# Moving the HGRN2 rounds one projection slot earlier and giving their normalisation a slot of its own before the attention ticks

A Trainium2 kernel in raw Bass, reviewed for correctness before it was run.

## The reference

~~~python
import math
import jax, jax.numpy as jnp
from jax import lax
import numpy as np
D_MODEL = 1024
BATCH = 1
SEQ = 512
DEPTH = 1
HEAD_DIM = 64
A_HEADS = 6
A_PATTERNS = ((128, 1), (512, 4), (2048, 16))
A_BLOCK = 128
B_HEADS = 4
B_KEY_DIM = 128
B_VAL_DIM = 64
B_CHUNK = 64
C_HEADS = 6
C_BLOCK = 256
C_TOPK = 3
C_QCHUNK = 32
N_BUCKETS = 32
MAX_DISTANCE = 2048
D_FF = 2816
CONV_WIDTH = 3
PLE_DIM = 256
EPS = 1e-6
NEG_BIG = -1e30
A_WIDTH = A_HEADS * HEAD_DIM
B_QK_WIDTH = B_HEADS * B_KEY_DIM
B_V_WIDTH = B_HEADS * B_VAL_DIM
C_WIDTH = C_HEADS * HEAD_DIM
MIX_WIDTH = A_WIDTH + B_V_WIDTH + C_WIDTH
IN_SPLIT_SIZES = (A_WIDTH, A_WIDTH, A_WIDTH, B_QK_WIDTH, B_QK_WIDTH, B_V_WIDTH, B_V_WIDTH, C_WIDTH, C_WIDTH, C_WIDTH)
IN_WIDTH = sum(IN_SPLIT_SIZES)
kernel_name = 'hybrid_dilated_hgrn2_moba_convffn'
def rms_norm(x, g):
    xf = x.astype(jnp.float32)
    y = xf * lax.rsqrt(jnp.mean(xf * xf, axis=-1, keepdims=True) + EPS)
    return (y * g.astype(jnp.float32)).astype(x.dtype)
def rel_bucket(dist):
    max_exact = N_BUCKETS // 2
    d = jnp.maximum(dist, 0)
    df = jnp.maximum(d, max_exact).astype(jnp.float32)
    large = max_exact + (jnp.log(df / max_exact) / math.log(MAX_DISTANCE / max_exact)
                         * (N_BUCKETS - max_exact)).astype(jnp.int32)
    large = jnp.minimum(large, N_BUCKETS - 1)
    return jnp.where(d < max_exact, d, large)
def dilated_branch(q, k, v, bias_table, window, dilation):
    Bsz, T, H, E = q.shape
    span = dilation * A_BLOCK
    Tp = -(-T // span) * span
    nb = Tp // span
    def to_blocks(a):
        a = jnp.pad(a, ((0, 0), (0, Tp - T), (0, 0), (0, 0)))
        a = a.reshape(Bsz, Tp // dilation, dilation, H, E).transpose(0, 2, 1, 3, 4)
        return a.reshape(Bsz, dilation, nb, A_BLOCK, H, E)
    def with_prev(a):
        prev = jnp.pad(a[:, :, :-1], ((0, 0), (0, 0), (1, 0), (0, 0), (0, 0), (0, 0)))
        return jnp.concatenate([prev, a], axis=3)
    qs = to_blocks(q)
    kk = with_prev(to_blocks(k))
    vv = with_prev(to_blocks(v))
    max_step = window // dilation
    qi = jnp.arange(A_BLOCK)[:, None]
    kj = jnp.arange(2 * A_BLOCK)[None, :]
    delta = qi + A_BLOCK - kj
    band = (delta >= 0) & (delta <= max_step)
    blk = jnp.arange(nb)[:, None, None]
    valid = band[None] & ((blk > 0) | (kj[None] >= A_BLOCK))
    bias = bias_table[:, rel_bucket(delta * dilation)]
    s = jnp.einsum('brnqhe,brnkhe->brnhqk', qs, kk) * (E ** -0.5) + bias
    s = jnp.where(valid[:, None], s, NEG_BIG)
    m = lax.stop_gradient(jnp.max(s, axis=-1, keepdims=True))
    pexp = jnp.exp(s - m)
    den = jnp.sum(pexp, axis=-1, keepdims=True)
    o = jnp.einsum('brnhqk,brnkhe->brnqhe', pexp / den, vv)
    lse = (m + jnp.log(den))[..., 0].transpose(0, 1, 2, 4, 3)
    def from_blocks(a):
        a = a.reshape((Bsz, dilation, nb * A_BLOCK) + a.shape[4:])
        a = jnp.swapaxes(a, 1, 2).reshape((Bsz, Tp) + a.shape[3:])
        return a[:, :T]
    return from_blocks(o), from_blocks(lse)
def dilated_attention(q, k, v, bias_table):
    outs, lses = [], []
    for window, dilation in A_PATTERNS:
        o, lse = dilated_branch(q, k, v, bias_table, window, dilation)
        outs.append(o)
        lses.append(lse)
    w = jax.nn.softmax(jnp.stack(lses, axis=0), axis=0)
    return jnp.einsum('gbth,gbthe->bthe', w, jnp.stack(outs, axis=0))
def hgrn2(q, z, i, g, lb, gnorm):
    Bsz, T, H, K = q.shape
    V = i.shape[-1]
    lb = lb.reshape(H, K)
    q = jax.nn.silu(q)
    sig = jax.nn.sigmoid(z)
    f = lb + (1.0 - lb) * sig
    log_f = jnp.log(jnp.maximum(f, 1e-30))
    kin = (1.0 - lb) * (1.0 - sig)
    Tp = -(-T // B_CHUNK) * B_CHUNK
    nc = Tp // B_CHUNK
    def chunks(a):
        a = jnp.pad(a, ((0, 0), (0, Tp - T), (0, 0), (0, 0)))
        return a.reshape(Bsz, nc, B_CHUNK, H, a.shape[-1]).transpose(1, 0, 3, 2, 4)
    causal = jnp.tril(jnp.ones((B_CHUNK, B_CHUNK), bool))[:, :, None]
    def step(S, xs):
        qc, kc, vc, gc = xs
        b = jnp.cumsum(gc, axis=2)
        diff = b[:, :, :, None, :] - b[:, :, None, :, :]
        decay = jnp.exp(jnp.where(causal, jnp.minimum(diff, 0.0), NEG_BIG))
        attn = jnp.einsum('bhik,bhjk,bhijk->bhij', qc, kc, decay)
        o = (jnp.einsum('bhij,bhjv->bhiv', attn, vc)
             + jnp.einsum('bhik,bhkv->bhiv', qc * jnp.exp(b), S))
        b_last = b[:, :, -1:, :]
        S = (jnp.exp(b_last[:, :, 0, :, None]) * S
             + jnp.einsum('bhjk,bhjv->bhkv', kc * jnp.exp(b_last - b), vc))
        return S, o
    S0 = jnp.zeros((Bsz, H, K, V), jnp.float32)
    _, o = lax.scan(step, S0, (chunks(q), chunks(kin), chunks(i), chunks(log_f)))
    o = o.transpose(1, 0, 3, 2, 4).reshape(Bsz, Tp, H, V)[:, :T]
    return rms_norm(o, gnorm) * jax.nn.silu(g)
def moba_attention(q, k, v, bias_table):
    Bsz, T, H, E = q.shape
    Tp = -(-T // C_BLOCK) * C_BLOCK
    nb = Tp // C_BLOCK
    topk = min(C_TOPK, nb)
    def heads_first(a):
        return jnp.pad(a, ((0, 0), (0, Tp - T), (0, 0), (0, 0))).transpose(0, 2, 1, 3)
    qh, kh, vh = heads_first(q), heads_first(k), heads_first(v)
    kb = kh.reshape(Bsz, H, nb, C_BLOCK, E)
    vb = vh.reshape(Bsz, H, nb, C_BLOCK, E)
    gate = jnp.einsum('bhte,bhne->bhtn', qh, jnp.mean(kb, axis=3))
    pos = jnp.arange(Tp)
    fully_past = jnp.arange(nb)[None, :] < (pos // C_BLOCK)[:, None]
    gate = jnp.where(fully_past, gate, NEG_BIG)
    gsel, idx = lax.top_k(gate, topk)
    sel_ok = gsel > 0.5 * NEG_BIG
    nq = Tp // C_QCHUNK
    def by_chunk(a):
        return a.reshape(Bsz, H, nq, C_QCHUNK, a.shape[-1]).transpose(2, 0, 1, 3, 4)
    bi = jnp.arange(Bsz)[:, None, None, None]
    hi = jnp.arange(H)[None, :, None, None]
    offs = jnp.arange(C_BLOCK)
    scale = E ** -0.5
    n_sel = topk * C_BLOCK
    def one_chunk(xs):
        qc, ic, okc, start = xs
        qpos = start + jnp.arange(C_QCHUNK)
        ksel = kb[bi, hi, ic]
        vsel = vb[bi, hi, ic]
        kpos = ic[..., None] * C_BLOCK + offs
        s_sel = (jnp.einsum('bhqe,bhqnle->bhqnl', qc, ksel) * scale
                 + bias_table[hi[..., None], rel_bucket(qpos[:, None, None] - kpos)])
        s_sel = jnp.where(okc[..., None], s_sel, NEG_BIG).reshape(Bsz, H, C_QCHUNK, n_sel)
        own = (start // C_BLOCK) * C_BLOCK
        kown = lax.dynamic_slice_in_dim(kh, own, C_BLOCK, axis=2)
        vown = lax.dynamic_slice_in_dim(vh, own, C_BLOCK, axis=2)
        rel = qpos[:, None] - (own + offs)[None, :]
        s_own = jnp.einsum('bhqe,bhle->bhql', qc, kown) * scale + bias_table[:, rel_bucket(rel)]
        s_own = jnp.where(rel >= 0, s_own, NEG_BIG)
        pr = jax.nn.softmax(jnp.concatenate([s_sel, s_own], axis=-1), axis=-1)
        return (jnp.einsum('bhqn,bhqne->bhqe', pr[..., :n_sel], vsel.reshape(Bsz, H, C_QCHUNK, n_sel, E))
                + jnp.einsum('bhql,bhle->bhqe', pr[..., n_sel:], vown))
    o = lax.map(one_chunk, (by_chunk(qh), by_chunk(idx), by_chunk(sel_ok), jnp.arange(nq) * C_QCHUNK))
    return o.transpose(1, 0, 3, 2, 4).reshape(Bsz, Tp, H, E)[:, :T]
def causal_dwconv(u, w, b):
    C = u.shape[-1]
    y = lax.conv_general_dilated(u, w[:, None, :].astype(u.dtype), window_strides=(1,),
                                 padding=((CONV_WIDTH - 1, 0),),
                                 dimension_numbers=('NWC', 'WIO', 'NWC'),
                                 feature_group_count=C)
    return y + b.astype(u.dtype)
def setup_inputs(seed: int = 0) -> dict:
    key = jax.random.key(seed)
    ks = jax.random.split(key, 17)
    f32 = jnp.float32
    def nrm(k, shape, scale):
        return jax.random.normal(k, shape, f32) * scale
    def gain(k, shape):
        return 1.0 + 0.02 * jax.random.normal(k, shape, f32)
    return {
        'x': nrm(ks[0], (BATCH, SEQ, D_MODEL), 1.0),
        'p': nrm(ks[1], (DEPTH, BATCH, SEQ, PLE_DIM), 1.0),
        'rel_bias': nrm(ks[2], (A_HEADS + C_HEADS, N_BUCKETS), 0.5),
        'norm_mix': gain(ks[3], (DEPTH, D_MODEL)),
        'w_in': nrm(ks[4], (DEPTH, D_MODEL, IN_WIDTH), D_MODEL ** -0.5),
        'w_out': nrm(ks[5], (DEPTH, MIX_WIDTH, D_MODEL), MIX_WIDTH ** -0.5),
        'lower_bounds': nrm(ks[6], (DEPTH, B_QK_WIDTH), 0.1),
        'hgrn_gnorm': gain(ks[7], (DEPTH, B_VAL_DIM)),
        'norm_ffn': gain(ks[8], (DEPTH, D_MODEL)),
        'w_up': nrm(ks[9], (DEPTH, D_MODEL, 2 * D_FF), D_MODEL ** -0.5),
        'conv_w': nrm(ks[10], (DEPTH, CONV_WIDTH, 2 * D_FF), CONV_WIDTH ** -0.5),
        'conv_b': nrm(ks[11], (DEPTH, 2 * D_FF), 0.01),
        'w_down': nrm(ks[12], (DEPTH, D_FF, D_MODEL), D_FF ** -0.5),
        'norm_ple': gain(ks[13], (DEPTH, D_MODEL)),
        'w_pe': nrm(ks[14], (DEPTH, PLE_DIM, D_MODEL), PLE_DIM ** -0.5),
        'w_pg': nrm(ks[15], (DEPTH, D_MODEL, D_MODEL), D_MODEL ** -0.5),
        'norm_final': gain(ks[16], (D_MODEL,)),
    }
def reference(x, p, rel_bias, norm_mix, w_in, w_out, lower_bounds, hgrn_gnorm, norm_ffn,
              w_up, conv_w, conv_b, w_down, norm_ple, w_pe, w_pg, norm_final):
    Bsz, T, _ = x.shape
    f32 = jnp.float32
    lb_sm = jax.nn.softmax(lower_bounds.astype(f32), axis=0)
    lb_all = jnp.cumsum(lb_sm, axis=0) - lb_sm[0]
    bias_a = rel_bias[:A_HEADS].astype(f32)
    bias_c = rel_bias[A_HEADS:].astype(f32)
    split_at = [int(s) for s in np.cumsum(IN_SPLIT_SIZES)[:-1]]
    for i in range(DEPTH):
        h = rms_norm(x, norm_mix[i])
        proj = (h @ w_in[i]).astype(f32)
        qa, ka, va, qb, fb, ib, gb, qc, kc, vc = jnp.split(proj, split_at, axis=-1)
        ya = dilated_attention(qa.reshape(Bsz, T, A_HEADS, HEAD_DIM), ka.reshape(Bsz, T, A_HEADS, HEAD_DIM),
                               va.reshape(Bsz, T, A_HEADS, HEAD_DIM), bias_a)
        yb = hgrn2(qb.reshape(Bsz, T, B_HEADS, B_KEY_DIM), fb.reshape(Bsz, T, B_HEADS, B_KEY_DIM),
                   ib.reshape(Bsz, T, B_HEADS, B_VAL_DIM), gb.reshape(Bsz, T, B_HEADS, B_VAL_DIM),
                   lb_all[i], hgrn_gnorm[i].astype(f32))
        yc = moba_attention(qc.reshape(Bsz, T, C_HEADS, HEAD_DIM), kc.reshape(Bsz, T, C_HEADS, HEAD_DIM),
                            vc.reshape(Bsz, T, C_HEADS, HEAD_DIM), bias_c)
        mix = jnp.concatenate([ya.reshape(Bsz, T, A_WIDTH), yb.reshape(Bsz, T, B_V_WIDTH),
                               yc.reshape(Bsz, T, C_WIDTH)], axis=-1).astype(x.dtype)
        x = x + mix @ w_out[i]
        h = rms_norm(x, norm_ffn[i])
        u = causal_dwconv(h @ w_up[i], conv_w[i], conv_b[i])
        ug, uv = jnp.split(u, 2, axis=-1)
        x = x + (jax.nn.silu(ug) * uv) @ w_down[i]
        gate = jax.nn.sigmoid(rms_norm(x, norm_ple[i]) @ w_pg[i])
        x = x + gate * (p[i].astype(x.dtype) @ w_pe[i])
    return rms_norm(x, norm_final)
_drawn_inputs = setup_inputs
def setup_inputs(seed=0):
    import zlib
    import numpy as np
    out = dict(_drawn_inputs(seed))
    spreads = {}
    factors = {'norm_mix': 6.067,
     'hgrn_gnorm': 8.0,
     'norm_ffn': 15.294,
     'conv_b': 29.46,
     'norm_ple': 200.0,
     'norm_final': 23.335,
     'w_pg': 22.928,
     'p': 8.0,
     'w_pe': 8.0}
    for name, (base, spread) in spreads.items():
        noise = np.random.default_rng([zlib.crc32(name.encode()), seed]).standard_normal(out[name].shape)
        drawn = base * np.exp(spread * noise) if base else spread * noise
        out[name] = __import__('jax').numpy.asarray(drawn.astype(out[name].dtype))
    for name, factor in factors.items():
        out[name] = (out[name] * factor).astype(out[name].dtype)
    return out
~~~

## The kernel before

This version passed the check below.

Parts that the change does not touch are left out, as marked.

~~~python
from contextlib import ExitStack
import numpy as np
import concourse.bass as bass
from concourse import mybir
ALU = mybir.AluOpType
ACT = mybir.ActivationFunctionType
F32 = mybir.dt.float32
F32R = mybir.dt.float32r
I32 = mybir.dt.int32
P = 128
SEQ = 512
D = 1024
KT = D // P
TT = SEQ // P
HEAD = 64
FF = 2816
FT = FF // P
PLE = 256
EPS = 1e-6
N_BUCKETS = 32
MAX_DISTANCE = 2048
HEADS = 12
PAIRS = HEADS // 2
B_HEADS = 4
LEVELS = 9
MASKED_LEVELS = 6
HALF_LEVEL = 7
TABLE = SEQ + P
LOG_FLOOR = float(np.log(1e-30))
SCALE = HEAD ** -0.5
NEG_BIG = -1e30
A_Q, A_K, A_V, B_Q, B_Z, B_I, B_G, C_Q, C_K, C_V = 0, 3, 6, 9, 13, 17, 19, 21, 24, 27
UNITS = []
GROUPS = []
def _unit(matrix, k0, nk, c0, nc=P):
    UNITS.append((matrix, k0, nk, c0, nc))
def _group(kind, index):
    GROUPS.append((kind, index, len(UNITS) - 1))
for _h in range(B_HEADS):
    _unit("w_in", 0, KT, (B_Z + _h) * P)
    _group("z", _h)
for _h in range(B_HEADS):
    _unit("w_in", 0, KT, (B_Q + _h) * P)
    _group("bq", _h)
# ... lines 45 to 54 left out
PROJ = len(UNITS)
for _f in range(KT):
    _unit("w_out", 0, KT, _f * P)
    _group("x", KT + _f)
UP = len(UNITS)
for _j in range(FT):
    _unit("w_up", 0, KT, _j * P)
    _group("gate", _j)
    _unit("w_up", 0, KT, FF + _j * P)
    _group("value", _j)
DOWN = len(UNITS)
for _f in range(KT):
    for _k0 in range(0, FT, KT):
        _unit("w_down", _k0, min(KT, FT - _k0), _f * P)
    _group("x", 2 * KT + _f)
PE_UNITS = len(UNITS)
for _c in range(2):
    _unit("w_pe", 0, PLE // P, _c * 512, 512)
PG = len(UNITS)
for _f in range(KT):
    _unit("w_pg", 0, KT, _f * P)
    _group("ple", _f)
N_UNITS = len(UNITS)
UP_PEELED, UP_ROUND = 8, 6
UP_PAIRS = UP_ROUND // 2
UP_ROUNDS = (2 * FT - UP_PEELED) // UP_ROUND
assert UP_PEELED + UP_ROUNDS * UP_ROUND == 2 * FT
RAW = 3
SPLIT = 3
TURN_LAG, VALUE_LAG = 4, 5
PROBS = 5
TURNED = 5
V_UNITS = [g[2] for g in GROUPS if g[0] == "v"]
ROUND_SLOT, ROUND_SLOTS = 9, 9
ROUNDS = 2 * (LEVELS + 1)
def rounds_in(slot):
    return [n for n in range(ROUNDS) if ROUND_SLOT + n * ROUND_SLOTS // ROUNDS == slot]
def fills_of(n):
    return [n] if n // 2 < LEVELS else [2 * n - 2 * LEVELS, 2 * n - 2 * LEVELS + 1]
def kept_after(fill):
    return fill + 1 + min(max(fill - 2 * HALF_LEVEL + 1, 0), 2)
FILLS = 2 * LEVELS + 4
B_OUT_SLOT = ROUND_SLOT + ROUND_SLOTS
STEPS = HEADS * TT
TICKS = STEPS + TURN_LAG
TICK_SLOTS = range(B_OUT_SLOT + 1, B_OUT_SLOT + 1 + TICKS // TT)
def tick_places(slot):
    return {PROJ - 1: (4, 5, 6, 7), PROJ: (1, 3, 4, 6), PROJ + 1: (0, 1, 2, 3)}.get(slot, (1, 3, 5, 7))
LAST_VALUES = 4
def values_place(slot):
    return 2
def ticks_in(slot):
    return [TT * TICK_SLOTS.index(slot) + i for i in range(TT)] if slot in TICK_SLOTS else []
def ticks_before_values(slot):
    here = sum(k <= values_place(slot) for k in tick_places(slot)) if slot in TICK_SLOTS else 0
    return TT * sum(s < slot for s in TICK_SLOTS) + here
def split_late(slot):
    return TICK_SLOTS[0] < slot < PROJ - 1
def head_of(n):
    return 2 * (n // (2 * TT)) + n % 2
def tile_of(n):
    return TT - 1 - n % (2 * TT) // 2
def rel_bucket(d):
    exact = N_BUCKETS // 2
    d = max(d, 0)
    if d < exact:
        return d
    return min(N_BUCKETS - 1, exact + int(np.log(d / exact) / np.log(MAX_DISTANCE / exact) * (N_BUCKETS - exact)))
def shape_constants():
    square = np.concatenate([np.eye(P), np.ones((P, P)), np.kron(np.eye(2), np.ones((HEAD, HEAD))), np.eye(P)[::-1]], 1)
    onehot = np.zeros((N_BUCKETS, TABLE))
    extra = np.full((HEADS, TABLE), NEG_BIG)
    for j in range(TABLE):
        d = SEQ - 1 - j
        onehot[rel_bucket(d), j] = 1
        if d >= 0:
            seen = (d <= 128) + (d % 4 == 0) + (d % 16 == 0)
# ... lines 132 to 145 left out
def build(nc, a, out):
    bias_dram = nc.dram_tensor("bias_table", [HEADS, TABLE], F32, kind="Internal").ap()
    with ExitStack() as ctx:
        def sb(name, shape, dt=F32, stack=ctx):
            return stack.enter_context(nc.sbuf_tensor(name, shape, dt))
        def sem(name):
            return ctx.enter_context(nc.semaphore(name))
# ... lines 153 to 181 left out
        b_kin, b_q = b_kq[:, 0, :, :], b_kq[:, 1, :, :]
        b_att = sb("b_att", [P, B_HEADS, 10 * P], F32, hgrn)
        b_chunk = sb("b_chunk", [P, 2, 2 * TT, HEAD], F32, hgrn)
        b_v = sb("b_v", [P, 2, TT, P], F32, hgrn)
# ... lines 186 to 222 left out
        banks = [ctx.enter_context(nc.psum_tensor(f"bank{i}", [P, 512], F32)) for i in range(8)]
        acc, score, turned, outs = banks[0:2], banks[2:4], banks[4:6], banks[6:8]
        PE_BANK = (2, 3, 6, 7)
        HALF_BANKS = ((banks[3], banks[7]), (banks[4], banks[5]))
# ... lines 227 to 241 left out
        squares_summed, root_chain, root_ready = sem("squares_summed"), sem("root_chain"), sem("root_ready")
        v_turned, v_ready = sem("v_turned"), sem("v_ready")
        z_chain, kin_arg, log_f, g_ready, kin_ready = (sem(s) for s in ("z_chain", "kin_arg", "log_f", "g_ready", "kin_ready"))
        f_ready, tot_ready, corner_zero, k_lo_blank = (sem(s) for s in ("f_ready", "tot_ready", "corner_zero", "k_lo_blank"))
        gate_ready, bq_ready = sem("gate_ready"), sem("bq_ready")
        qk_ready, b_spread = sem("qk_ready"), sem("b_spread")
        b_scored, b_kept, b_out, b_squared = (sem(s) for s in ("b_scored", "b_kept", "b_out", "b_squared"))
# ... lines 249 to 267 left out
        GROUP_OF = {g[2]: i for i, g in enumerate(GROUPS)}
        GROUP_AT = {(g[0], g[1]): i for i, g in enumerate(GROUPS)}
        def wait_taken(eng, group, rnd=0):
# ... lines 271 to 273 left out
            else:
                eng.wait_ge(acc_taken, rnd * UP_ROUND + sum(g[0] != "x" for g in GROUPS[:group + 1]))
        def tot_at(level):
            return 1024 - (2048 >> level)
# ... lines 278 to 283 left out
        ATT_AT = {(b, b): b for b in range(TT)}
        ATT_AT.update({(0, 1): 4, (2, 3): 5, (0, 2): 6, (0, 3): 7, (1, 2): 8, (1, 3): 9})
        def values_before_tick(m):
            return sum(ticks_before_values(u + 1) <= m for u in V_UNITS)
        w_dram = {name: a[name][0] for name in ("w_in", "w_out", "w_up", "w_down", "w_pe", "w_pg")}
        @block.sync
# ... lines 290 to 322 left out
                if u == PG + RAW:
                    sp.wait_ge(unit_done, PE_UNITS)
                    sp.dma_start(gain_row[:, :], a["norm_final"].rearrange("(o d) -> o d", o=1).to_broadcast([P, D]))\
                      .then_inc(gain_in, 16)
            for t, done, count in ((0, y_dve, 1), (1, y_act, 1), (2, y_dve, 2), (3, y_act, 2)):
                sp.wait_ge(done, count)
                sp.dma_start(out[0, t * P:(t + 1) * P, :], y_rows[:, t, :]).then_inc(stored, 16)
            sp.wait_ge(stored, 16 * TT)
        @block.tensor
        def _(pe):
            def products(bank, slot, k, nc_cols, c, x_hi, x_lo, first, last):
                at = k * nc_cols + c
                hi, lo = w_hi[:, slot, at:at + P], w_lo[:, slot, at:at + P]
                pe.matmul(bank, hi, x_hi, start=first, stop=False)
                pe.matmul(bank, hi, x_lo, start=False, stop=False)
                return pe.matmul(bank, lo, x_hi, start=False, stop=last)
            def wait_h(stage, k):
                pe.wait_ge(h_lo_ready, stage * KT + k + 1)
            def begin_unit(u, group, rnd=0):
                pe.wait_ge(wlo_ready, rnd * UP_ROUND + (u + 1))
                if group >= 2:
                    wait_taken(pe, group - 2, rnd)
            def sum_squares(stage):
                pe.wait_ge(sumsq_ready, KT * stage)
                pe.matmul(turned[0][:, :], ones, sumsq[:, :], start=True, stop=True).then_inc(squares_summed, 1)
            def spread_row():
                pe.wait_ge(diag_ready, 1)
                pe.matmul(turned[1][:, :], ones, scratch[:, 0, :], start=True, stop=True).then_inc(row_spread, 1)
            def b_round(n):
                level, pair = n // 2, n % 2
                if n < 2:
                    pe.wait_ge(bq_ready, B_HEADS)
                    pe.wait_ge(kin_ready, B_HEADS)
                else:
                    pe.wait_ge(qk_ready, n - 1)
                fills = fills_of(n)
                keys, queries = b_kin[:, pair, :], b_q[:, pair, :]
                if fills[-1] >= 2:
                    pe.wait_ge(b_kept, kept_after(fills[-1] - 2))
                bank = score[fills[0] % 2]
                if level <= MASKED_LEVELS:
                    for c in range(2 * TT):
                        for half in range(2):
                            at = (2 * c + half) * HEAD
                            mm = pe.matmul(bank[half * HEAD:(half + 1) * HEAD, c * HEAD:(c + 1) * HEAD],
                                           keys[:, at:at + HEAD], queries[:, at:at + HEAD], start=True, stop=True)
                elif level == HALF_LEVEL:
                    for b in range(TT):
                        for hh in range(2):
                            at = hh * SEQ + b * P
                            mm = pe.matmul(bank[hh * HEAD:(hh + 1) * HEAD, b * HEAD:(b + 1) * HEAD],
                                           keys[:, at:at + HEAD], queries[:, at + HEAD:at + P], start=True, stop=True)
                elif level == HALF_LEVEL + 1:
                    for c in range(TT):
                        at = 2 * c * P
                        mm = pe.matmul(bank[:, c * P:(c + 1) * P], keys[:, at:at + P], queries[:, at + P:at + 2 * P],
                                       start=True, stop=True)
                else:
                    for hh, fill in enumerate(fills):
                        at = hh * SEQ
                        for jb in range(2):
                            mm = pe.matmul(score[fill % 2][:, 2 * jb * P:2 * (jb + 1) * P],
                                           keys[:, at + jb * P:at + (jb + 1) * P], queries[:, at + 2 * P:at + 4 * P],
                                           start=True, stop=True)
                        if hh == 0:
                            mm.then_inc(b_scored, 1)
                mm.then_inc(b_scored, 1)
            def b_values(pair):
                pe.wait_ge(b_kept, kept_after(FILLS - 1))
                pe.wait_ge(b_spread, 4)
                pe.wait_ge(corner_zero, 1)
                pe.wait_ge(v_ready, pair + 1)
                for ib in range(TT):
                    for jb in range(ib + 1):
                        at = ATT_AT[jb, ib] * P
                        for hh in range(2):
                            rows = slice(hh * HEAD, (hh + 1) * HEAD)
                            mm = pe.matmul(outs[pair][rows, ib * P:(ib + 1) * P], b_v[:, pair, jb, rows],
                                           b_att[:, 2 * pair + hh, at:at + P], start=(jb == 0), stop=(jb == ib))
                mm.then_inc(b_out, 1)
            def b_norm_sum(pair):
                pe.wait_ge(b_squared, pair + 1)
                pe.wait_ge(v_ready, sum(u + 1 <= B_OUT_SLOT for u in V_UNITS))
                pe.matmul(turned[1 - pair][:, :], half_ones, b_f[:, pair, SEQ:2 * SEQ], start=True, stop=True)\
                  .then_inc(b_summed, 1)
            def turn_values(unit):
                g = V_UNITS.index(unit)
                wait_taken(pe, GROUP_OF[unit])
                steps_turned = ticks_before_values(unit + 1) - TURN_LAG
                if steps_turned > 0:
                    pe.wait_ge(probs_t_ready, min(steps_turned, STEPS))
                if g:
                    pe.wait_ge(v_ready, g)
                for t in range(TT):
                    mm = pe.transpose(turned[0][:, t * P:(t + 1) * P], v_t[:, t * P:(t + 1) * P], ident)
                mm.then_inc(v_turned, 1)
            def step_score(n):
                head, i = head_of(n), tile_of(n)
                pair = head // 2
                if n % (2 * TT) == 0:
                    pe.wait_ge(q_ready, 2 * (pair + 1))
                    pe.wait_ge(k_ready, 4 * (pair + 1))
                if n >= 2:
                    pe.wait_ge(logits, n - 1)
                if n == 0:
                    pe.wait_ge(k_lo_blank, 2)
                keys, hh, queries = (i + 1) * P, head % 2, slice(i * P, (i + 1) * P)
                pe.matmul(score[n % 2][:, 0:keys], q_both[:, pair % 3, hh, queries], k_both[:, pair % 3, hh, 0:keys],
                          start=True, stop=False)
                pe.matmul(score[n % 2][:, 0:keys], q_both[:, pair % 3, hh, queries], k_lo[:, pair % 3, hh, 0:keys],
                          start=False, stop=True).then_inc(scored, 1)
            def step_turn(n):
                pe.wait_ge(normed, n + 1)
                if n >= 2:
# ... lines 437 to 439 left out
                if n % 2 == 0:
                    pe.wait_ge(v_ready, values_before_tick(n + TURN_LAG))
                for b in range(tile_of(n) + 1):
                    mm = pe.transpose(turned[n % 2][:, b * P:(b + 1) * P], probs[:, n % PROBS, b * P:(b + 1) * P], flip)
                mm.then_inc(probs_turned, 1)
            def values_of_four(n):
                pair = n // (2 * TT)
                pe.wait_ge(probs_t_ready, n + 4)
                if n % (2 * TT) == 0:
                    pe.wait_ge(v_ready, 2 + pair + 1)
                    if pair < 2:
                        pe.wait_ge(b_normed, pair + 1)
                    else:
                        pe.wait_ge(mix_ready, pair - 1)
                for step in (n, n + 2):
                    i = tile_of(step)
                    for jb in range(i + 1):
                        for hh in range(2):
                            rows = slice(hh * HEAD, (hh + 1) * HEAD)
                            mm = pe.matmul(outs[pair % 2][rows, i * P:(i + 1) * P], v_tok[:, pair % 3, jb, rows],
                                           probs_t[:, (step + hh) % TURNED, jb * P:(jb + 1) * P], start=(jb == 0), stop=(jb == i))
                mm.then_inc(weighted, 1)
            def tick(m):
                if 0 <= m - TURN_LAG < STEPS:
                    step_turn(m - TURN_LAG)
                if m >= VALUE_LAG and (m - VALUE_LAG) % 4 == 3:
                    values_of_four(m - VALUE_LAG - 3)
                if m < STEPS:
                    step_score(m)
            def mixers(slot, k):
                for at, n in zip((1, 4, 6), rounds_in(slot)):
                    if k == at:
                        b_round(n)
                if slot == B_OUT_SLOT:
                    if k == 1:
                        b_values(0)
                    if k == 4:
                        b_values(1)
                if slot == B_OUT_SLOT + 1 and k == 2:
                    b_norm_sum(0)
                if slot == B_OUT_SLOT + 1 and k == 4:
                    b_norm_sum(1)
                for at, m in zip(tick_places(slot), ticks_in(slot)):
                    if k == at:
                        tick(m)
                if slot == TICK_SLOTS[-1] and k == LAST_VALUES:
                    values_of_four(STEPS - 4)
                if slot - 1 in V_UNITS and k == values_place(slot):
                    turn_values(slot - 1)
            pe.wait_ge(ident_in, 16)
            for t in range(TT):
                pe.wait_ge(x_in[t], 16)
                if t >= 2:
                    pe.wait_ge(x_kept_dve, t - 1)
                    pe.wait_ge(x_kept_act, t - 1)
                for f in range(KT):
                    bank = banks[(2, 3, 6, 7)[t % 2 * 2 + f // 4]]
                    mm = pe.transpose(bank[:, f % 4 * P:(f % 4 + 1) * P], x_rows[:, t, f * P:(f + 1) * P], ident)
                    if f % 4 == 3:
                        mm.then_inc(x_turned, 1)
                if t == 2:
                    pe.wait_ge(vec_in, 16 * 5)
                    pe.transpose(banks[4][:, 0:4 * KT + 1], vec_rows[:, :], ident[0:4 * KT + 1, 0:4 * KT + 1])\
                      .then_inc(vec_turned, 1)
            def turn_conv():
                pe.wait_ge(conv_in, 16 * 2)
                pe.wait_ge(vec_ready, 1)
                for c in range(4):
                    mm = pe.transpose(banks[4][:, c * 2 * FT:(c + 1) * 2 * FT], conv_rows[:, c, :], ident[0:2 * FT, 0:2 * FT])
                mm.then_inc(conv_turned, 1)
            def look_up_bias():
                pe.wait_ge(table_in, 16 * 3)
# ... lines 512 to 514 left out
            for u in range(PROJ):
                begin_unit(u, GROUP_OF[u])
                for k in range(KT):
                    if u == 0:
                        wait_h(0, k)
                    if u == 1 and k == 5:
                        pe.wait_ge(square_in, 16)
                        spread_row()
                    if u == 2 and k == 5:
                        turn_conv()
                    if u == 3 and k == 5:
                        look_up_bias()
                    mm = products(acc[u % 2][:, :], u % SPLIT, k, P, 0, h_hi[:, k, :], h_lo[:, k, :], k == 0, k == KT - 1)
# ... lines 528 to 535 left out
            for u in range(PROJ, UP):
                early = u < PROJ + 2
                begin_unit(u, GROUP_OF[u])
                for k in range(KT - 1 if early else KT):
                    if u == PROJ and k == 3:
                        pe.wait_ge(b_mixed, 2)
                    elif u == PROJ and k < 7:
                        pe.wait_ge(mix_ready, k + 1 if k < 3 else k - 1)
                    mm = products(acc[u % 2][:, :], u % SPLIT, k, P, 0, *mixed(k), k == 0, k == KT - 1)
# ... lines 545 to 606 left out
            for f in range(KT - 1):
                u, group = PG + f, GROUP_AT["ple", f]
                begin_unit(u, group)
                for k in range(KT):
                    if f == 0:
                        wait_h(2, k)
                    if f and k == 6:
                        turn_result(f - 1)
                    mm = products(acc[group % 2][:, :], u % SPLIT, k, P, 0, h_hi[:, k, :], h_lo[:, k, :], k == 0, k == KT - 1)
# ... lines 616 to 624 left out
            for h in range(2):
# ... lines 626 to 628 left out
                for k in range(KT):
                    mm = products(acc[(group + h) % 2][:, half], u % SPLIT, k, P, 0, h_hi[:, k, half], h_lo[:, k, half],
                                  k == 0, k == KT - 1)
                    if h and k == 2:
                        turn_result(KT - 2)
                    if h and k == 6:
                        pe.wait_ge(y_squared, TT * (KT - 3))
                        turn_half(0)
# ... lines 637 to 639 left out
        def _(act):
# ... lines 641 to 677 left out
            def take(group, rnd=0):
# ... lines 679 to 697 left out
                elif kind == "bq":
                    wait_taken(act, group)
                    part = b_q[:, i // 2, (i % 2) * SEQ:(i % 2 + 1) * SEQ]
                    act.activation(part, part, ACT.Silu).then_inc(bq_ready, 1)
                elif kind in ("gate", "value"):
                    c = i if kind == "gate" else FT + i
# ... lines 704 to 733 left out
            def key_of(h):
                act.wait_ge(kin_arg, h + 1)
                part = b_kin[:, h // 2, (h % 2) * SEQ:(h % 2 + 1) * SEQ]
                act.activation(part, part, ACT.Exp, scale=-1.0).then_inc(kin_ready, 1)
            def forget_of(h):
                act.wait_ge(g_ready, h + 1)
# ... lines 740 to 748 left out
            def b_square(pair):
                act.wait_ge(b_out, pair + 1)
                act.activation(b_f[:, pair, SEQ:2 * SEQ], outs[pair][:, :], ACT.Square).then_inc(b_squared, 1)
            def b_rstd_of(pair):
                v, r = b_tot[:, pair, 0:SEQ], b_tot[:, pair, SEQ:2 * SEQ]
                act.wait_ge(b_summed, pair + 1)
# ... lines 755 to 773 left out
                act.wait_ge(logits, n + 1)
                act.activation(probs[:, n % PROBS, 0:keys], probs[:, n % PROBS, 0:keys], ACT.Exp, scale=-1.0,
                               bias=row_min[:, n:n + 1], accum_out=row_sum[:, n:n + 1]).then_inc(exped, 1)
            def step_keep(n):
                keys = (tile_of(n) + 1) * P
                act.wait_ge(probs_turned, n + 1)
                if n >= TURNED:
                    act.wait_ge(weighted, (n - TURNED) // 4 + 1)
                act.activation(probs_t[:, n % TURNED, 0:keys], turned[n % 2][:, 0:keys], ACT.Copy).then_inc(probs_t_ready, 1)
            def bias_of(pair):
                return bass.AP(tensor=bias_dram.tensor, offset=2 * pair * TABLE, ap=[[1, P], [TABLE, 2], [1, SEQ]])
            def mixers(slot):
                for i, n in enumerate(rounds_in(slot)):
                    split_piece(slot, i)
                    if n // 2 == HALF_LEVEL:
                        spread_chunks(n % 2)
                if slot == B_OUT_SLOT:
                    act.wait_ge(b_kept, kept_after(FILLS - 1))
                    act.wait_ge(table_out, 16)
                    load_bias(0)
                    load_bias(1)
                    b_square(0)
                    b_square(1)
                for i, m in enumerate(ticks_in(slot)):
                    if m % (2 * TT) == 0 and 2 * TT <= m < (PAIRS - 1) * 2 * TT:
                        act.wait_ge(logits, m)
                        load_bias(m // (2 * TT) + 1)
                    if 0 <= m - TURN_LAG < STEPS:
                        step_keep(m - TURN_LAG)
                    if m < STEPS:
                        step_exp(m)
                    if slot == B_OUT_SLOT + 1 and i in (1, 2):
                        b_rstd_of(i - 1)
                    if slot < PROJ - 1:
                        split_piece(slot, i)
                if ROUND_SLOT <= slot < PROJ - 1:
                    for n in range(len(rounds_in(slot) or ticks_in(slot)), 2):
                        split_piece(slot, n)
            def square_rows(t):
                act.wait_ge(x_in[t], 16)
                if t:
                    act.wait_ge(rows_squared, t)
                act.activation(scratch[:, 2:4, :].rearrange("p a n -> p (a n)"), x_rows[:, t, :], ACT.Square,
                               accum_out=stat[:, 0, t:t + 1]).then_inc(rows_squared, 1)
            for t in range(TT):
                if t < 3:
                    square_rows(t)
                else:
                    act.wait_ge(vec_turned, 1)
                    act.activation(vec_cols[:, :], banks[4][:, 0:4 * KT + 1], ACT.Copy, scale=-0.5).then_inc(vec_ready, 1)
                    split_hi(0)
                act.wait_ge(x_turned, 2 * t + 2)
                act.activation(x_t[:, 4:8, t * P:(t + 1) * P],
                               banks[(3, 7)[t % 2]][:, :].rearrange("p (f c) -> p f c", f=4), ACT.Copy).then_inc(x_kept_act, 1)
            act.wait_ge(x_kept_act, TT)
            act.wait_ge(x_kept_dve, TT)
            act.wait_ge(vec_ready, 1)
            for f in range(KT):
                gain_x(0, f)
            square_rows(3)
            split_hi(1)
            act.wait_ge(filled, 1)
            def beside_unit(u):
                beside = u == PROJ + 1
                kind = GROUPS[GROUP_OF[u - 1]][0] if u - 1 in GROUP_OF else None
                if beside:
                    mixers(u)
                if kind == "x":
                    take(GROUP_OF[u - 1])
                if u == UP + 1:
                    root(1)
                    act.preload_act_table(ACT.Silu)
                if u == PROJ - 1:
                    for n in range(2):
                        split_piece(u, n)
                if u + 2 < N_UNITS:
                    split_hi(u + 2)
                if u == PE_UNITS:
                    act.preload_act_table_set("natural_log_exp_and_others")
                if u == 1:
                    spread()
                if u == PE_UNITS + 1:
                    root(2)
                    act.preload_act_table(ACT.Sigmoid)
                if 2 <= u < 2 + B_HEADS:
                    key_of(u - 2)
                    forget_of(u - 2)
                if kind not in (None, "x"):
                    take(GROUP_OF[u - 1])
                if u == ROUND_SLOT + 1:
                    act.preload_act_table_set("natural_log_exp_and_others")
                if u == 3:
                    act.wait_ge(conv_turned, 1)
                    act.activation(conv_cols[:, :, :], banks[4][:, 0:8 * FT].rearrange("p (c b) -> p c b", c=4),
                                   ACT.Copy).then_inc(conv_ready, 1)
                if u == 6:
                    act.wait_ge(table_ready, 2)
                    act.dma_start(bias_dram, table[:, :]).then_inc(table_out, 16)
                if u <= PROJ and not beside:
                    mixers(u)
                if u == DOWN + 10:
                    act.wait_ge(p_turned, 1)
                    for c in range(2):
                        act.activation(p_hi[:, c, :], turned[c][:, :], ACT.Copy).then_inc(p_hi_ready, 1)
                if PE_UNITS <= u < PG:
                    for c in range(4):
                        f = 4 * (u - PE_UNITS) + c
                        if c < 3:
                            act.wait_ge(pe_done, 3 * (u - PE_UNITS) + c + 1)
                        else:
                            act.wait_ge(unit_done, u + 1)
                        act.activation(pe_out[:, f, :], banks[PE_BANK[f % 4]][:, :], ACT.Copy).then_inc(pe_kept, 1)
                if PG + 1 < u < N_UNITS - 1:
                    square_result(u - 2 - PG)
            for u in range(UP + UP_PEELED):
                beside_unit(u)
            with act.Fori(0, UP_ROUNDS, 1) as rnd:
                for u in range(UP + UP_PEELED, UP + UP_PEELED + UP_ROUND):
                    split_hi(u + 2, rnd)
                    take(GROUP_OF[u - 1], rnd)
            for u in range(DOWN, N_UNITS):
# ... lines 895 to 925 left out
        def _(dve):
# ... lines 927 to 1040 left out
            def split_piece(slot, hh):
                kind, i, _ = GROUPS[GROUP_OF[slot - 1]]
                own, other = (slice(h * HEAD, (h + 1) * HEAD) for h in (hh, 1 - hh))
                if kind == "q" and 0 <= hh < 2:
                    dve.wait_ge(q_hi_ready, 2 * i + hh + 1)
                    dve.tensor_tensor(q_both[other, i % 3, hh, :], scratch[own, 0, :],
                                      q_both[own, i % 3, hh, :].bitcast(F32), ALU.subtract).then_inc(q_ready, 1)
                elif kind == "k" and 0 <= hh < 2:
                    dve.wait_ge(k_hi_ready, 2 * i + hh + 1)
                    dve.tensor_copy(k_both[other, i % 3, hh, :], k_both[own, i % 3, hh, :].bitcast(F32)).then_inc(k_ready, 1)
# ... lines 1051 to 1072 left out
            def decayed(n):
                level, pair = n // 2, n % 2
                dve.wait_ge(b_scored, n - 1)
                if level == 1:
                    dve.wait_ge(f_ready, B_HEADS)
                    ins = dve.tensor_tensor(b_q[:, pair, :], b_q[:, pair, :], b_f[:, pair, :], ALU.mult)
                else:
# ... lines 1080 to 1090 left out
            def keep_scores(n):
                level, pair = n // 2, n % 2
                for hh, fill in enumerate(fills_of(n)):
# ... lines 1094 to 1117 left out
                    ins.then_inc(b_kept, 1)
            def b_norm(pair):
                v, r, c = b_tot[:, pair, 0:SEQ], b_tot[:, pair, SEQ:2 * SEQ], b_f[:, pair, 0:SEQ]
                dve.wait_ge(b_rstd, pair + 1)
# ... lines 1122 to 1139 left out
            def keep_values(unit):
                g = V_UNITS.index(unit)
                dve.wait_ge(v_turned, g + 1)
                if g >= 5:
                    dve.wait_ge(weighted, 2 * (g - 4))
                to = b_v[:, g, :, :] if g < 2 else v_tok[:, (g - 2) % 3, :, :]
                dve.tensor_copy(to, turned[0][:, :].rearrange("p (t c) -> p t c", t=TT)).then_inc(v_ready, 1)
            def step_logits(n):
                head, i = head_of(n), tile_of(n)
# ... lines 1149 to 1158 left out
                dve.wait_ge(exped, n + 1)
                dve.reciprocal(row_inv[:, n:n + 1], row_sum[:, n:n + 1]).then_inc(inverted, 1)
            def keep_mixed(pair):
                dve.wait_ge(weighted, 2 * (pair + 1))
                dve.tensor_copy(mix_a_hi[:, pair, :], outs[pair % 2][:, :]).then_inc(mix_hi_ready, 1)
                dve.wait_ge(mix_hi_ready, pair + 1)
                dve.tensor_tensor(mix_a_lo[:, pair, :], outs[pair % 2][:, :], mix_a_hi[:, pair, :].bitcast(F32), ALU.subtract)\
                   .then_inc(mix_ready, 1)
            def mixers(slot):
                for i, n in enumerate(rounds_in(slot)):
                    if 2 <= n + 1 < ROUNDS:
                        decayed(n + 1)
                    keep_scores(n)
                    split_piece(slot, i - 1)
                first = ticks_in(slot)[0] if slot in TICK_SLOTS else 0
                values_at = ticks_before_values(slot) - first if slot - 1 in V_UNITS else None
                if values_at == 0 or (values_at is not None and slot not in TICK_SLOTS):
                    keep_values(slot - 1)
                for i, m in enumerate(ticks_in(slot)):
                    if m < STEPS:
                        step_logits(m)
                    if 0 < m <= STEPS:
                        step_invert(m - 1)
                    if i == 0 and split_late(slot):
                        split_lo(slot + 2)
                    if values_at == i + 1:
                        keep_values(slot - 1)
                    if m - VALUE_LAG >= 0 and (m - VALUE_LAG) % (2 * TT) == 2 * TT - 1:
                        keep_mixed((m - VALUE_LAG) // (2 * TT))
                    if slot < PROJ - 1:
                        split_piece(slot, i - 1)
                    if (slot - B_OUT_SLOT, i) in ((1, 3), (2, 1)):
                        b_norm(slot - B_OUT_SLOT - 1)
                    if (slot - B_OUT_SLOT, i) in ((3, 3), (4, 3)):
                        b_mix(slot - B_OUT_SLOT - 3)
                if slot == TICK_SLOTS[-1]:
                    keep_mixed(PAIRS - 1)
                if ROUND_SLOT <= slot < PROJ - 1:
                    for hh in range(max(len(rounds_in(slot) or ticks_in(slot)) - 1, 0), 2):
                        split_piece(slot, hh)
            for t in range(TT):
                dve.wait_ge(x_turned, 2 * t + 1)
                dve.tensor_copy(x_t[:, 0:4, t * P:(t + 1) * P], banks[(2, 6)[t % 2]][:, :].rearrange("p (f c) -> p f c", f=4))\
                   .then_inc(x_kept_dve, 1)
            split_lo(0)
            dve.wait_ge(x_kept_dve, TT)
            dve.wait_ge(x_kept_act, TT)
            for f in range(KT):
                lo_x(0, f)
            split_lo(1)
            rstd_of_rows()
            dve.wait_ge(ident_in, 16)
            diagonal()
            def finish_table():
                dve.wait_ge(table_in, 16 * 3)
                dve.wait_ge(table_sum, 1)
                dve.scalar_tensor_tensor(out=table[:, 0:512], in0=outs[0][0:HEADS, :], scalar=-1.0, in1=extra[:, 0:512],
                                         op0=ALU.mult, op1=ALU.subtract).then_inc(table_ready, 1)
                dve.scalar_tensor_tensor(out=table[:, 512:TABLE], in0=outs[1][0:HEADS, 0:TABLE - 512], scalar=-1.0,
                                         in1=extra[:, 512:TABLE], op0=ALU.mult, op1=ALU.subtract).then_inc(table_ready, 1)
            def beside_unit(u):
                beside = u == PROJ + 1
                kind = GROUPS[GROUP_OF[u - 1]][0] if u - 1 in GROUP_OF else None
                if beside:
                    mixers(u)
                if u == UP + 1:
                    root_step(1)
                if u - 1 in GROUP_OF:
                    take(GROUP_OF[u - 1])
                if u == PROJ - 1:
                    for hh in range(2):
                        split_piece(u, hh)
                if u + 2 < N_UNITS and not split_late(u):
                    split_lo(u + 2)
                if kind:
                    use(GROUP_OF[u - 1])
                if u == 4:
                    finish_table()
                if UP + 2 < u <= DOWN + 1 and (u - UP) % 2 == 1:
                    split_act((u - UP) // 2 - 1)
                if u <= PROJ and not beside:
                    mixers(u)
                if u == DOWN + 10:
# ... lines 1242 to 1316 left out
        def _(pool):
# ... lines 1318 to 1329 left out
            for level in range(1, LEVELS - 1):
# ... lines 1331 to 1333 left out
                if level == 1:
                    pool.wait_ge(f_ready, B_HEADS)
                else:
                    pool.wait_ge(tot_ready, level - 1)
# ... lines 1338 to 1362 left out
_INS = ["x", "p", "rel_bias", "norm_mix", "w_in", "w_out", "hgrn_gnorm", "norm_ffn", "w_up", "conv_w", "conv_b",
        "w_down", "norm_ple", "w_pe", "w_pg", "norm_final"]
def kernel(**inputs):
# ... lines 1366 to 1370 left out
    aps = {name[3:]: nc.dram_tensor(name, v.shape, mybir.dt.from_np(v.dtype), kind="ExternalInput").ap()
           for name, v in arrays.items()}
    out = nc.dram_tensor("out", (1, SEQ, D), F32, kind="ExternalOutput").ap()
# ... lines 1374 to 1376 left out
~~~

## The change

The HGRN2 score rounds start one unit sooner, in slots 8 to 16 rather than 9 to 17, and the output products follow in slot 17. The attention ticks stay in slots 19 to 31. Slot 18 is then free for the head norm (square sums, inverse roots, normalisation), which no longer sits between the first attention ticks on ScalarE and VectorE. Waits are narrowed to match: each of the first two rounds waits only for its own pair of heads, and each square sum waits only for the value transposes that precede it.

~~~diff
--- before.py
+++ after.py
@@ -84,9 +84,9 @@
 TURN_LAG, VALUE_LAG = 4, 5
 PROBS = 5
 TURNED = 5
 V_UNITS = [g[2] for g in GROUPS if g[0] == "v"]
-ROUND_SLOT, ROUND_SLOTS = 9, 9
+ROUND_SLOT, ROUND_SLOTS = 8, 9
 ROUNDS = 2 * (LEVELS + 1)
 def rounds_in(slot):
     return [n for n in range(ROUNDS) if ROUND_SLOT + n * ROUND_SLOTS // ROUNDS == slot]
 def fills_of(n):
@@ -96,9 +96,9 @@
 FILLS = 2 * LEVELS + 4
 B_OUT_SLOT = ROUND_SLOT + ROUND_SLOTS
 STEPS = HEADS * TT
 TICKS = STEPS + TURN_LAG
-TICK_SLOTS = range(B_OUT_SLOT + 1, B_OUT_SLOT + 1 + TICKS // TT)
+TICK_SLOTS = range(B_OUT_SLOT + 2, B_OUT_SLOT + 2 + TICKS // TT)
 def tick_places(slot):
     return {PROJ - 1: (4, 5, 6, 7), PROJ: (1, 3, 4, 6), PROJ + 1: (0, 1, 2, 3)}.get(slot, (1, 3, 5, 7))
 LAST_VALUES = 4
 def values_place(slot):
@@ -350,10 +350,10 @@
                 pe.matmul(turned[1][:, :], ones, scratch[:, 0, :], start=True, stop=True).then_inc(row_spread, 1)
             def b_round(n):
                 level, pair = n // 2, n % 2
                 if n < 2:
-                    pe.wait_ge(bq_ready, B_HEADS)
-                    pe.wait_ge(kin_ready, B_HEADS)
+                    pe.wait_ge(bq_ready, 2 * (n + 1))
+                    pe.wait_ge(kin_ready, 2 * (n + 1))
                 else:
                     pe.wait_ge(qk_ready, n - 1)
                 fills = fills_of(n)
                 keys, queries = b_kin[:, pair, :], b_q[:, pair, :]
@@ -401,9 +401,9 @@
                                            b_att[:, 2 * pair + hh, at:at + P], start=(jb == 0), stop=(jb == ib))
                 mm.then_inc(b_out, 1)
             def b_norm_sum(pair):
                 pe.wait_ge(b_squared, pair + 1)
-                pe.wait_ge(v_ready, sum(u + 1 <= B_OUT_SLOT for u in V_UNITS))
+                pe.wait_ge(v_ready, sum(u + 1 <= B_OUT_SLOT + pair for u in V_UNITS))
                 pe.matmul(turned[1 - pair][:, :], half_ones, b_f[:, pair, SEQ:2 * SEQ], start=True, stop=True)\
                   .then_inc(b_summed, 1)
             def turn_values(unit):
                 g = V_UNITS.index(unit)
@@ -476,9 +476,9 @@
                     if k == 4:
                         b_values(1)
                 if slot == B_OUT_SLOT + 1 and k == 2:
                     b_norm_sum(0)
-                if slot == B_OUT_SLOT + 1 and k == 4:
+                if slot == B_OUT_SLOT + 1 and k == 5:
                     b_norm_sum(1)
                 for at, m in zip(tick_places(slot), ticks_in(slot)):
                     if k == at:
                         tick(m)
@@ -801,15 +801,16 @@
                     if 0 <= m - TURN_LAG < STEPS:
                         step_keep(m - TURN_LAG)
                     if m < STEPS:
                         step_exp(m)
-                    if slot == B_OUT_SLOT + 1 and i in (1, 2):
-                        b_rstd_of(i - 1)
                     if slot < PROJ - 1:
                         split_piece(slot, i)
                 if ROUND_SLOT <= slot < PROJ - 1:
                     for n in range(len(rounds_in(slot) or ticks_in(slot)), 2):
                         split_piece(slot, n)
+                if slot == B_OUT_SLOT + 1:
+                    b_rstd_of(0)
+                    b_rstd_of(1)
             def square_rows(t):
                 act.wait_ge(x_in[t], 16)
                 if t:
                     act.wait_ge(rows_squared, t)
@@ -859,9 +860,9 @@
                     key_of(u - 2)
                     forget_of(u - 2)
                 if kind not in (None, "x"):
                     take(GROUP_OF[u - 1])
-                if u == ROUND_SLOT + 1:
+                if u == ROUND_SLOT + 2:
                     act.preload_act_table_set("natural_log_exp_and_others")
                 if u == 3:
                     act.wait_ge(conv_turned, 1)
                     act.activation(conv_cols[:, :, :], banks[4][:, 0:8 * FT].rearrange("p (c b) -> p c b", c=4),
@@ -1186,17 +1187,18 @@
                     if m - VALUE_LAG >= 0 and (m - VALUE_LAG) % (2 * TT) == 2 * TT - 1:
                         keep_mixed((m - VALUE_LAG) // (2 * TT))
                     if slot < PROJ - 1:
                         split_piece(slot, i - 1)
-                    if (slot - B_OUT_SLOT, i) in ((1, 3), (2, 1)):
-                        b_norm(slot - B_OUT_SLOT - 1)
                     if (slot - B_OUT_SLOT, i) in ((3, 3), (4, 3)):
                         b_mix(slot - B_OUT_SLOT - 3)
                 if slot == TICK_SLOTS[-1]:
                     keep_mixed(PAIRS - 1)
                 if ROUND_SLOT <= slot < PROJ - 1:
                     for hh in range(max(len(rounds_in(slot) or ticks_in(slot)) - 1, 0), 2):
                         split_piece(slot, hh)
+                if slot == B_OUT_SLOT + 1:
+                    b_norm(0)
+                    b_norm(1)
             for t in range(TT):
                 dve.wait_ge(x_turned, 2 * t + 1)
                 dve.tensor_copy(x_t[:, 0:4, t * P:(t + 1) * P], banks[(2, 6)[t % 2]][:, :].rearrange("p (f c) -> p f c", f=4))\
                    .then_inc(x_kept_dve, 1)
~~~

## The check

The check is the build for the chip, then a run in the instruction-level simulator with its race detector on. The run must end, and the outputs must be finite and agree with the reference within bounds. The ways it can end:

A. it passes
B. a data race: two accesses to the same memory (SBUF, PSUM or DRAM) that nothing orders, a PSUM bank conflict among them
C. a semaphore race: a wait that different increments can meet, or an increment or clear that is not ordered with a wait and can change what the wait sees
D. deadlock or hang: instructions wait on each other for ever, whether the build finds the cycle, the simulator stops, or the run times out
E. NaN or inf turns up in an output or on the way
F. wrong values: finite, but they differ from the reference by more than the check allows
G. a read of memory that was never written or still holds another tile's data, or an access out of bounds
H. the build refuses the kernel: no space, an operand or instruction that the hardware rules do not allow, or a check of the builder such as low-precision accumulation
I. the chip stops the program with an error

## The review, before the run

**Slot arithmetic.** `w_in` has 30 column blocks, so `PROJ` = 30. With `ROUND_SLOT` = 8, rounds 0-2 fall in slot 8, 3-4 in 9, 5-6 in 10, 7-8 in 11, 9-11 in 12, 12-13 in 13, 14-15 in 14, 16-17 in 15 and 18-19 in 16. `B_OUT_SLOT` is 17. `TICK_SLOTS` is `range(19, 32)`, as before, so everything computed from it is unchanged: `split_late`, `ticks_before_values`, `values_before_tick`, the last values in slot 31. The table preload moves to `ROUND_SLOT + 2` and so stays at unit 10.

**First rounds (`bq_ready`, `kin_ready`).** Unit 7 is the last `bq` head, and rounds 0 and 1 now run inside unit 8.
- Round 0 (k = 1) needs heads 0 and 1, count 2. The shown ScalarE increments run in head order, and `b_q[:, i // 2, ...]` puts those heads in pair 0.
- Round 1 (k = 4) needs count 4. ScalarE reaches it in `take` of unit 7 at its slot 8, which needs unit 7 finished and taken, and nothing later from TensorE.
- `decayed(2)` writes `b_q[:, 0]` after `b_scored` ≥ 1, behind round 0's wait. `decayed(3)` writes pair 1 after `b_scored` ≥ 2, behind count 4. ScalarE's last Silu touches only pair 1.
- Round 2 (k = 6) needs `qk_ready` ≥ 1 and `b_kept` ≥ `kept_after(0)` = 1. VectorE gives both in slot 8. `f_ready` should be complete by slot 5, where `forget_of(3)` runs.

**Slot 14.** Half-level rounds now share a slot with q/k splitting, if the hidden unit order is q, k, v. ScalarE issues piece 0, `spread_chunks(0)`, piece 1, `spread_chunks(1)`. VectorE finishes `keep_scores(14)` and `keep_scores(15)` before its first piece, so no cycle is visible.

**Slot 17.** `b_values` waits for `kept_after(21)` = 24, supplied by VectorE in slot 16. ScalarE may block in `b_square(1)` until TensorE's k = 4. VectorE may then wait on a hi piece, but TensorE needs nothing from VectorE's slot 17 before k = 4. The slot has neither rounds nor ticks, so both trailing loops run from 0 to 2 and make both pieces.

**Slot 18 and the `turned` banks.** This deserves the least trust.
- `b_norm_sum(0)` writes `turned[1]`. Value transposes use only `turned[0]`, so dropping the slot-18 value from its wait is sound.
- `b_norm_sum(1)` writes `turned[0]` at k = 5. Any value transpose in slot 18 is issued at k = 2, and `u + 1 <= B_OUT_SLOT + pair` counts it.
- VectorE computes `values_at` = 0 in a slot without ticks, so `keep_values` precedes `b_norm(0)` and `b_norm(1)`. The chain `keep_values`, `v_ready`, `b_norm_sum(1)`, `b_rstd_of(1)`, `b_norm(1)` has no back edge.
- ScalarE's own `take` also precedes its `b_rstd_of` calls.
- The next writer of `turned[0]` is `step_turn(0)` in slot 20. It waits on `normed`, and ScalarE's `step_exp(0)` now comes after both `b_rstd_of` calls, so the order is stronger than before.

**Other reuse.**
- Score banks: `step_score(0)` follows `b_values` on TensorE, which waited for every kept fill.
- `outs`: `values_of_four` keeps its `b_normed` waits.
- `b_tot` and `b_f`: overwritten only behind `b_out`, hence behind the last `b_kept`.
- Bias load: keeps its waits on `b_kept` and `table_out`.

**`b_mix`.** It now runs at ticks 7 and 11 of VectorE (slots 20 and 21), still after both `b_norm` calls and in the same relative order, so chain counts hold. Its body is not shown. A dependency on work issued late by another engine would be a hang, but no such work appears in ScalarE's `mixers`.

**Numerics and operands.** No arithmetic, shape or dtype changes.

The remaining doubt is in hidden bodies (`b_mix`, GpSimd's program, aliased SBUF).

Chances: A 0.88, B 0.04, C 0.02, D 0.03, E 0.005, F 0.015, G 0.005, H 0.003, I 0.002.

Forecast: A.

## The result

The version passed the check. It also gave the right result on a Trainium2 chip.

## An earlier try

An earlier version of this change deadlocked:

~~~text
DeadlockException: Deadlock detected!
simulate(): machine quiescent with 36 timeline(s) still parked — deadlock:
  core 0 I-110: parked on SemWait { wait: SyncWait { sync_type: semaphore, id: 104, ant_name: Some("wlo_ready"), wait_mode: sem_ge_imm, wait_value: Some(22), wait_reg: None }, receive_overhead_ns: 0 }
  core 0 I-1198: parked on DeviceAcquire { device: Engine { engine: PE, component: WAIT_STAGE }, role: OTHER, parts: DeviceParts { mask: 65535, mode: 0 } }
  core 0 I-1198: parked on SemWait { wait: SyncWait { sync_type: semaphore, id: 142, ant_name: Some("v_ready"), wait_mode: sem_ge_imm, wait_value: Some(4), wait_reg: None }, receive_overhead_ns: 29 }
  core 0 I-1200: parked on DeviceAcquire { device: Engine { engine: PE, component: WAIT_STAGE }, role: OTHER, parts: DeviceParts { mask: 65535, mode: 0 } }
  core 0 I-3827: parked on SemWait { wait: SyncWait { sync_type: semaphore, id: 160, ant_name: Some("b_summed"), wait_mode: sem_ge_imm, wait_value: Some(1), wait_reg: None }, receive_overhead_ns: 8 }
  core 0 I-3829: parked on DeviceAcquire { device: Engine { engine: Activation, component: WAIT_STAGE }, role: OTHER, parts: DeviceParts { mask: 65535, mode: 0 } }
[cut]
~~~

From that version to this one:

~~~diff
--- before.py
+++ after.py
@@ -396,19 +396,19 @@
                     for jb in range(ib + 1):
                         at = ATT_AT[jb, ib] * P
                         for hh in range(2):
                             rows = slice(hh * HEAD, (hh + 1) * HEAD)
                             mm = pe.matmul(outs[pair][rows, ib * P:(ib + 1) * P], b_v[:, pair, jb, rows],
                                            b_att[:, 2 * pair + hh, at:at + P], start=(jb == 0), stop=(jb == ib))
                 mm.then_inc(b_out, 1)
             def b_norm_sum(pair):
                 pe.wait_ge(b_squared, pair + 1)
-                pe.wait_ge(v_ready, sum(u <= B_OUT_SLOT for u in V_UNITS))
+                pe.wait_ge(v_ready, sum(u + 1 <= B_OUT_SLOT + pair for u in V_UNITS))
                 pe.matmul(turned[1 - pair][:, :], half_ones, b_f[:, pair, SEQ:2 * SEQ], start=True, stop=True)\
                   .then_inc(b_summed, 1)
             def turn_values(unit):
                 g = V_UNITS.index(unit)
                 wait_taken(pe, GROUP_OF[unit])
                 steps_turned = ticks_before_values(unit + 1) - TURN_LAG
                 if steps_turned > 0:
                     pe.wait_ge(probs_t_ready, min(steps_turned, STEPS))
                 if g:
~~~

## Which parts matter

Each of these was run through the same check:

- the change without its part at lines 88 to 88 (from `ROUND_SLOT, ROUND_SLOTS = 9, 9`) of the kernel before: deadlocked ("DeadlockException: Deadlock detected! / simulate(): machine quiescent with 17 timeline(s) still parked — deadlock: /   core 0 I-134: parked on SemWait { wait: SyncWait { sync_type: semaphore, id: 104, ant_name: Some("wlo_ready"), wait_mode: sem_ge_imm, wait_value: Some(34), wait_reg: None }, receive_overhead_ns: 0 }")
- the change without its part at lines 100 to 355 (from `TICK_SLOTS = range(B_OUT_SLOT + 1, B_OUT_SLOT + 1 + TICKS // TT)`) of the kernel before: deadlocked ("DeadlockException: Deadlock detected! / simulate(): machine quiescent with 19 timeline(s) still parked — deadlock: /   core 0 I-124: parked on SemWait { wait: SyncWait { sync_type: semaphore, id: 104, ant_name: Some("wlo_ready"), wait_mode: sem_ge_imm, wait_value: Some(29), wait_reg: None }, receive_overhead_ns: 0 }")
- the change without its part at lines 405 to 480 (from `pe.wait_ge(v_ready, sum(u + 1 <= B_OUT_SLOT for u in V_UNITS))`) of the kernel before: failed with a data race ("PsumBankConflict: PSUM bank conflict (core 0): DVE READ(bank4) and the earlier PE WRITE(bank4) both use PSUM bank 4, partitions 0-31, and nothing orders them: the earlier instruction is PE instruction #801 and engine DVE is only synchronized with PE instructions through #794. Two engines may not access one 2048-byte PSUM bank within the same 32-partition quadrant at the same time, reads included and whether or not their bytes overlap (here partitions 0-127 on PE and 0-127 on DVE): the bank is one single-ported RAM per partition and the hardware does not ")

## Why

The change stands on two relations: which value transposes each square sum waits for, and where the ticks sit relative to the projection units. The runs bear on both.

**`v_ready` in slot 18.** `B_OUT_SLOT` is 17, so the norm sums run in slot 18. In TensorE's `mixers`, `b_norm_sum(0)` at k = 2 stands before `turn_values(slot - 1)`, also at k = 2 because `values_place` returns 2. `b_norm_sum(1)` comes later, at k = 5.

The earlier try used `sum(u <= B_OUT_SLOT for u in V_UNITS)` for both pairs, and TensorE parked on `v_ready` with value 4. The only edit since is the new expression, which asks pair 0 for `u <= 16` and pair 1 for `u <= 17`. The deadlock went away, so unit 17 is the fourth value unit; pair 0 now waits for 3 and pair 1 for 4.

In the earlier try TensorE, at the first sum, waited for VectorE's `keep_values(17)`. That waits for `v_turned`, and TensorE issues the fourth transpose just after the sum it was parked in. The printed wait on `b_summed` ≥ 1 is ScalarE behind the same sum.

Pair 0 can do with 3 because it writes `turned[1]`, while value transposes and `keep_values` use `turned[0]`. Pair 1 writes `turned[0]` and must wait for the fourth copy. With the old expression and k = 4 put back, both pairs wait for 3. The run then reported a conflict on bank 4, which is `turned[0]`: VectorE's read had no order with a PE write. That fits `keep_values(17)` against `b_norm_sum(1)`. One count too many for pair 0 is a deadlock, one too few for pair 1 a race.

On VectorE, slot 18 has no ticks, so `values_at` is 0 and `keep_values` precedes `b_norm(0)` and `b_norm(1)`. With `b_norm(1)` first, the chain through `b_rstd`, `b_summed` and `v_ready` would close on itself (not run).

**Tick slots.** `range(B_OUT_SLOT + 2, ...)` with `ROUND_SLOT` = 8 keeps the ticks in slots 19 to 31. Both halves are needed.
- With `ROUND_SLOT` left at 9 the ticks fall in 20 to 32. TensorE at slot 30, k = 6, waits for `mix_ready` ≥ 5. That needs `keep_mixed(4)`, which follows `values_of_four(36)` at tick 44, now in slot 31. That run deadlocked, parked on `wlo_ready` ≥ 34, which fits VectorE stopped between `split_lo(32)` in slot 30 and `split_lo(33)` in slot 31.
- With the old `TICK_SLOTS` (and the old first-round waits) the ticks fall in 18 to 30, and that run deadlocked too. Its parked `wlo_ready` ≥ 29 fits VectorE stopped in slot 26 before `split_lo(28)`. Tick 32 then waits for `k_ready` ≥ 20, whose pieces VectorE would make later in the same slot, after `step_logits(32)`. This needs pair 4's k to be unit 25, an inference from unit order in lines left out.

**First rounds.** Round 0 needs heads 0 and 1 (count 2), round 1 all four. The run with the old counts of 4 got far past slot 8, so the narrower waits are not what avoids a deadlock there. A count of 2 for round 1 would leave its pair unordered with the Silu (not run).

**Moved calls.** Left inside the tick loops, `b_rstd_of` and `b_norm(0)` would never be issued, since slot 18 has no ticks; `b_normed` would then fall short (not run).

**Not settled.** No run separates k = 5 from the new count, or the first-round waits from `TICK_SLOTS`. The bodies of `b_rstd_of`, `b_norm` and `b_mix` are partly or wholly left out.

## On a chip

This version also gave the right result on a Trainium2 chip, but one correct run does not itself prove the order on bank 4: the Trainium skill's page "PSUM — Partial Sum Buffer" says a near-miss collision can corrupt reads even without raising the error. The order rests on the `v_ready` wait in the code and on the race detector's pass.

## The review in hindsight

The forecast was right. The deciding step was the one on the `turned` banks: "`b_norm_sum(0)` writes `turned[1]`. Value transposes use only `turned[0]`", together with pair 1's wait counting the transpose at k = 2. It also named this place as the least trusted, which is where both the earlier deadlock and the leave-out race arose.

One gap is real. It called the smaller count for pair 0 "sound" but did not see that it is required. In TensorE's `mixers`, `b_norm_sum(0)` stands above `turn_values` at the same k, so a count that included the slot-18 value could never be met. Its statement of no back edge covered only pair 1's chain.

It showed that the tick slots were unchanged without showing how tight they are. The wait for `mix_ready` ≥ 5 at slot 30, k = 6, against tick 44 was countable from printed lines.

## What to carry to other kernels

When work moves between slots and its wait counts are computed from slot numbers, place each wait and the instruction that finally satisfies it in program order on the waiting engine. A count that includes an item the same engine issues later deadlocks, as the earlier try did; a count that omits the last reader of a bank about to be written races unless something else orders the two, as the leave-out run did. When two users share one formula but write different banks, work out the count for each. A shift of a whole schedule by one slot must be counted against both its fixed producers and its fixed consumers.
